# A change to a kernel

A Trainium2 kernel in Tile for eight cores. Each change is traced through the code before it is run; then its result is given, and at the end why.

## The inputs

From the reference program:

~~~python
D_MODEL = 1024
BATCH = 1
SEQ = 2048
DEPTH = 1
HEAD_DIM = 64
D_MIX = D_MODEL
D_ATTN = D_MIX // 2
D_SGU = D_MIX - D_ATTN
N_ATTN_HEADS = D_ATTN // HEAD_DIM
N_SGU_GROUPS = D_SGU // HEAD_DIM
SGU_GROUP_DIM = D_SGU // N_SGU_GROUPS
D_IN_PROJ = 3 * D_ATTN + 2 * D_SGU
DILATED_BRANCHES = ((128, 1), (512, 4), (2048, 16))
SGU_CHUNK = 128
D_FF = 4 * D_MODEL
N_REL_BUCKETS = 32
REL_MAX_DISTANCE = 1024
RMS_EPS = 1e-6
LN_EPS = 1e-5
NEG_INF = -1e30
kernel_name = "hymba_dilated_attn_gmlp_sandwich"
_drawn_inputs = setup_float32
def setup_float32(seed: int = 0) -> dict:
    key = jax.random.key(0)
    ks = jax.random.split(key, 16)
    f32 = jnp.float32
    def nrm(k, shape, scale):
        return jax.random.normal(k, shape, f32) * scale
    def gain(k, shape):
        return 1.0 + 0.05 * jax.random.normal(k, shape, f32)
    return {
        "x": jax.random.normal(ks[0], (BATCH, SEQ, D_MODEL), f32),
        "g_pre_mix": gain(ks[1], (DEPTH, D_MODEL)),
        "w_in": nrm(ks[2], (DEPTH, D_MODEL, D_IN_PROJ), D_MODEL ** -0.5),
        "sgu_ln_g": gain(ks[3], (DEPTH, D_SGU)),
        "sgu_ln_b": nrm(ks[4], (DEPTH, D_SGU), 0.02),
        "sgu_w": nrm(ks[5], (DEPTH, N_SGU_GROUPS, SGU_CHUNK, SGU_CHUNK), SGU_CHUNK ** -0.5),
        "sgu_b": gain(ks[6], (DEPTH, N_SGU_GROUPS, SGU_CHUNK)),
        "w_out": nrm(ks[7], (DEPTH, D_MIX, D_MODEL), D_MIX ** -0.5),
        "g_post_mix": gain(ks[8], (DEPTH, D_MODEL)),
        "g_pre_ffn": gain(ks[9], (DEPTH, D_MODEL)),
        "w_ff1": nrm(ks[10], (DEPTH, D_MODEL, D_FF), D_MODEL ** -0.5),
        "w_ff2": nrm(ks[11], (DEPTH, D_FF, D_MODEL), D_FF ** -0.5),
        "g_post_ffn": gain(ks[12], (DEPTH, D_MODEL)),
        "rel_bias": nrm(ks[13], (N_REL_BUCKETS, N_ATTN_HEADS), 0.5),
    }
def setup_float32(seed=0):
    import zlib
    import numpy as np
    out = dict(_drawn_inputs(seed))
    spreads = {}
    factors = {'sgu_ln_b': 5.746}
    for name, (base, spread) in spreads.items():
        noise = np.random.default_rng([zlib.crc32(name.encode()), seed]).standard_normal(out[name].shape)
        drawn = base * np.exp(spread * noise) if base else spread * noise
        out[name] = __import__('jax').numpy.asarray(drawn.astype(out[name].dtype))
    for name, factor in factors.items():
        out[name] = (out[name] * factor).astype(out[name].dtype)
    return out
def setup_inputs():
    return {k: jnp.asarray(v).astype(jnp.bfloat16) for k, v in setup_float32(0).items()}
~~~

## The kernel

This version passes the check below.

~~~python
import math
import ml_dtypes
import numpy as np
import concourse.bass as bass
from concourse import mybir
from concourse.libnrt import PhysicalAddress, get_fabric
from concourse.replica_groups import logical_to_physical_core_id
BF = mybir.dt.bfloat16
F32 = mybir.dt.float32
I32 = mybir.dt.int32
AF = mybir.ActivationFunctionType
OP = mybir.AluOpType
AX = mybir.AxisListType
ET = mybir.EngineType
SYNC = mybir.DependencyInfo(mybir.DependencyClass.Sync, mybir.DependencyReason.DATA)
NOSYNC = mybir.DependencyInfo(mybir.DependencyClass.NoSync, mybir.DependencyReason.DATA)
G = [list(range(8))]
NEG = -1e30
DILS = (1, 4, 16)
VB = 384
def input_shard_spec():
    seq = ("core_a", "core_b", "hbm")
    return {"x": (None, seq, None), "rel_bias": (None, seq)}
def _bucket(rel):
    n = np.abs(rel)
    nf = np.maximum(n, 1).astype(np.float32)
    large = 8 + (np.log(nf / np.float32(8)) / np.float32(math.log(128.0)) * np.float32(8)).astype(np.int32)
    large = np.minimum(large, 15)
    return np.where(rel > 0, 16, 0) + np.where(n < 8, n, large)
def _onehot():
    oh = np.zeros((32, 2, 3, 129), np.float32)
    for b, d in enumerate(DILS):
        for s in range(2):
            oh[_bucket(np.arange(-64, 65) * (d if s else -d)), s, b, np.arange(129)] = 1.0
    return oh.reshape(32, 774).astype(ml_dtypes.bfloat16)
def kernel(tc, ins, outs):
    nc = tc.nc
    with tc.manual_schedule(engines={ET.PE, ET.SP, ET.DVE, ET.Activation, ET.Pool}):
        _body(tc, nc, ins, outs)
def _body(tc, nc, ins, outs):
    x = ins["x"][0]
    w_in = ins["w_in"][0].rearrange("(k p) c -> p k c", p=128)
    w_out = ins["w_out"][0].rearrange("(k p) c -> p k c", p=128)
    w1 = ins["w_ff1"][0].rearrange("(k p) c -> p k c", p=128)
    w2 = ins["w_ff2"][0].rearrange("(k p) c -> p k c", p=128)
    out = outs[0][0].rearrange("(r i p) c -> p i r c", p=128, i=2)
    ident_d = nc.inline_tensor(np.eye(128).astype(ml_dtypes.bfloat16), name="ident_c")
    flip_d = nc.inline_tensor(np.eye(128)[::-1].astype(ml_dtypes.bfloat16), name="flip_c")
    onehot_d = nc.inline_tensor(_onehot(), name="onehot_c")
    fvec = nc.dram_tensor("fvec", [6, VB], BF)
    mscr = nc.dram_tensor("mscr", [3, 2048], F32)
    with tc.sbuf_pool(name="pers", bufs=1) as P, tc.sbuf_pool(name="wts", bufs=14) as W, \
            tc.psum_pool(name="ps", bufs=4) as PS:
        att = tc.sbuf_pool(name="att", bufs=1)
        A = att.__enter__()
        xt = P.tile([128, 2, 1024], BF, name="xt")
        xv = x.rearrange("(i p) c -> p i c", p=128)
        nc.sync.dma_start(out=xt[:, 0, :], in_=xv[:, 0, :])
        nc.scalar.dma_start(out=xt[:, 1, :], in_=xv[:, 1, :])
        ident = P.tile([128, 128], BF, name="ident")
        nc.sync.dma_start(out=ident[:], in_=ident_d[:, :])
        graw = P.tile([16, 128], BF, name="graw")
        nc.sync.dma_start(out=graw[0:8, :], in_=ins["g_pre_mix"][0].rearrange("(k p) -> k p", p=128))
        nc.sync.dma_start(out=graw[8:16, :], in_=ins["g_pre_ffn"][0].rearrange("(k p) -> k p", p=128))
        def wtile(src, name, shape=(128, 8, 512), after=None):
            t = W.tile(list(shape), BF, name=name, tag="w")
            d = nc.sync.dma_start(out=t[:], in_=src)
            if after is not None:
                tc.add_manual_dep(d.ins, after.ins.name, SYNC, reason="pace")
            return t
        onehot = A.tile([32, 774], BF, name="onehot", tag="vg", bufs=2)
        nc.sync.dma_start(out=onehot[:], in_=onehot_d[:, :])
        rb = P.tile([32, 1], BF, name="rb")
        nc.sync.dma_start(out=rb[:], in_=ins["rel_bias"][:, :])
        wq = wtile(w_in[:, :, 0:512], "wq")
        rbrow = P.tile([1, 32], BF, name="rbrow")
        nc.sync.dma_start(out=rbrow[:], in_=ins["rel_bias"][:, :].rearrange("n o -> o n"))
        wk = wtile(w_in[:, :, 512:1024], "wk")
        wv = wtile(w_in[:, :, 1024:1536], "wv")
        flip = P.tile([128, 128], BF, name="flip")
        nc.sync.dma_start(out=flip[:], in_=flip_d[:, :])
        mhalf = P.tile([128, 1], F32, name="mhalf")
        nc.vector.memset(mhalf[:], -0.5)
        warm = P.tile([128, 1], F32, name="warm")
        nc.scalar.activation(warm[:], mhalf[:], AF.Gelu_apprx_tanh)
        fvs = []
        for z in range(2):
            fv = A.tile([1, 3, VB], BF, name="fv", tag="rc", bufs=2)
            nc.gpsimd.memset(fv[:], NEG)
            fvs.append(fv)
        wz = A.tile([128, 512], BF, name="wz", tag="pT", bufs=6)
        nc.vector.memset(wz[:], 0.0)
        wp = PS.tile([128, 512], F32, name="warm_ps", tag="o")
        for _ in range(14):
            nc.tensor.matmul(wp[:], wz[:, 0:128], wz[:], start=True, stop=True)
        half = P.tile([128, 2], BF, name="half")
        nc.gpsimd.memset(half[:], 0.0)
        nc.gpsimd.memset(half[0:64, 0:1], 1.0)
        nc.gpsimd.memset(half[64:128, 1:2], 1.0)
        def bank(tag, name, dt=F32):
            return PS.tile([128, 512 if dt == F32 else 1024], dt, name=name, tag=tag)
        def st(name, n=1):
            return P.tile([128, n], F32, name=name, tag="small", bufs=32)
        def rstd_of(ssq, d, eps, name, scale=None):
            m = st(name + "m")
            nc.vector.tensor_scalar(m[:], ssq, 1.0 / d if scale is None else scale, eps, OP.mult, OP.add)
            r = st(name + "r")
            nc.gpsimd.tensor_tensor(r[:], m[:], mhalf[:], OP.pow)
            return r
        gT = P.tile([128, 16], F32, name="gT")
        def sumsq(src, nm, dve=False):
            sq = P.tile([128, 1024], BF, name=nm + "sq", tag="junk", bufs=2)
            ss = P.tile([128, 1], F32, name=nm + "ss")
            if dve:
                nc.vector.scalar_tensor_tensor(sq[:], src, 1.0, src, OP.mult, OP.mult, accum_out=ss[:])
            else:
                nc.scalar.activation(sq[:], src, AF.Square, accum_out=ss[:])
            return ss
        def scaled(src, r, nm):
            hn = P.tile([128, 1024], BF, name=nm + "hn", tag="hn", bufs=2)
            for hf in range(2):
                nc.vector.tensor_scalar(hn[:, 512 * hf:512 * hf + 512], src[:, 512 * hf:512 * hf + 512], r[:], None, OP.mult)
            return hn
        def transposed(hn, dstT, goff, nm, i):
            for hf in range(2):
                pt = bank("b", nm + f"pt{hf}", BF)
                for z in range(4):
                    k = 4 * hf + z
                    nc.tensor.transpose(pt[:, z * 128:(z + 1) * 128], hn[:, k * 128:(k + 1) * 128], ident[:])
                for z in range(4):
                    k = 4 * hf + z
                    o = dstT[:, k, i * 128:(i + 1) * 128]
                    if hf:
                        nc.scalar.activation(o, pt[:, z * 128:(z + 1) * 128], AF.Copy, scale=gT[:, goff + k:goff + k + 1])
                    else:
                        nc.vector.tensor_scalar(o, pt[:, z * 128:(z + 1) * 128], gT[:, goff + k:goff + k + 1], None, OP.mult)
        sguT = P.tile([128, 4, 256], BF, name="sguT")
        attnT = P.tile([128, 4, 256], BF, name="attnT")
        band = P.tile([128, 3, 256], BF, name="band")
        b1 = P.tile([128, 16, 16], BF, name="b1")
        b4 = P.tile([128, 4, 64], BF, name="b4")
        b16 = P.tile([128, 128], BF, name="b16")
        if True:
            hT = A.tile([128, 8, 256], BF, name="hT")
            xx = [sumsq(xt[:, i, :], f"n{i}", dve=(i == 1)) for i in range(2)]
            rs = [rstd_of(xx[i][:], 1024, 1e-6, f"n{i}") for i in range(2)]
            hn = [scaled(xt[:, i, :], rs[i], f"n{i}") for i in range(2)]
            t = bank("o", "gT_ps", BF)
            nc.tensor.transpose(t[:, 0:16], graw[:], ident[0:16, 0:16])
            nc.vector.tensor_copy(gT[:], t[:, 0:16])
            for i in range(2):
                transposed(hn[i], hT, 0, f"n{i}", i)
            for z in range(2):
                t = bank("o", f"fv_ps{z}")
                nc.tensor.matmul(t[0:1, 0:387], rb[:], onehot[:, 387 * z:387 * z + 387], start=True, stop=True)
                nc.vector.tensor_copy(fvs[z][:, :, 127:256], t[0:1, 0:387].rearrange("p (b n) -> p b n", b=3))
                nc.gpsimd.dma_start(out=fvec[3 * z:3 * z + 3, :].unsqueeze(0), in_=fvs[z][:])
            sqk = A.tile([64, 8, 2, 256], BF, name="sqk", tag="s8")
            sv = A.tile([64, 8, 256], BF, name="sv", tag="s4")
            qk = A.tile([128, 2, 2048], BF, name="qk")
            vT = A.tile([64, 2048], BF, name="vT", tag="r4")
            vaug = A.tile([128, 3, 16, 128], BF, name="vaug")
            nc.gpsimd.memset(qk[64:128, :, :], 0.0)
            nc.gpsimd.memset(vaug[:, :, :, 64:128], 1.0)
            nc.gpsimd.dma_start(out=band[:], in_=bass.AP(fvec, 0, [[1, 128], [VB, 3], [1, 256]]))
            def proj(w, which):
                for pr in range(2):
                    t = bank("b", f"pj{which}{pr}")
                    for u in range(2):
                        m = 2 * pr + u
                        for k in range(8):
                            nc.tensor.matmul(t[:, u * 256:(u + 1) * 256], w[:, k, m * 128:(m + 1) * 128], hT[:, k, :],
                                             start=(k == 0), stop=(k == 7))
                    for par in range(2):
                        h0 = 4 * pr + par
                        o = sqk[:, h0:h0 + 3:2, which, :] if which < 2 else sv[:, h0:h0 + 3:2, :]
                        src = t[64 * par:64 * par + 64, :].rearrange("p (u n) -> p u n", u=2)
                        if pr:
                            nc.scalar.activation(o, src, AF.Copy, scale=0.125 if which == 0 else 1.0)
                        elif which == 0:
                            nc.vector.tensor_scalar(o, src, 0.125, None, OP.mult)
                        else:
                            nc.vector.tensor_copy(o, src)
            proj(wq, 0)
            proj(wk, 1)
            qkr = qk[0:64].rearrange("p i (r f) -> p i r f", r=8)
            with tc.collective(replica_groups=G, shared_outs=[qkr, vT[:]], sems=2) as cc:
                inc = cc.remote_dma_broadcast_einops(qkr, sqk[:], remote_sem=cc.sems[0],
                                                     rearrange="R p S i f -> S p i R f")
                wzv = wtile(w_in[:, :, 2048:2560], "wzv")
                wzu = wtile(w_in[:, :, 1536:2048], "wzu")
                proj(wv, 2)
                cc.wait_inc(cc.sems[0], inc, acquire=[qkr])
                inc2 = cc.remote_dma_broadcast_einops(vT[:].rearrange("p (r f) -> p r f", r=8), sv[:],
                                                      remote_sem=cc.sems[1], rearrange="R p S f -> S p R f")
                trig = cc.last_trigger
                cc.wait_inc(cc.sems[1], inc2, acquire=[vT[:]])
            wsraw = A.tile([128, 8, 128], BF, name="wsraw")
            d = nc.sync.dma_start(out=wsraw[:], in_=ins["sgu_w"][0].rearrange("g t s -> t g s"))
            tc.add_manual_dep(d.ins, trig.ins.name, SYNC, reason="pace")
            lng = A.tile([128, 512], BF, name="lng")
            nc.sync.dma_start(out=lng[:], in_=ins["sgu_ln_g"][0].partition_broadcast(128))
            lnb = A.tile([128, 512], BF, name="lnb")
            nc.sync.dma_start(out=lnb[:], in_=ins["sgu_ln_b"][0].partition_broadcast(128))
            bst = A.tile([128, 4, 128], BF, name="bst")
            sb4 = ins["sgu_b"][0].rearrange("(p h) t -> h p t", h=2)
            for h in range(2):
                nc.sync.dma_start(out=bst[64 * h:64 * h + 64, :, :], in_=sb4[h].partition_broadcast(64))
            gpm = P.tile([128, 1024], BF, name="gpm")
            gpf = P.tile([128, 1024], BF, name="gpf")
            wo = [None, None]
            wo[1] = wtile(w_out[:, 4:8, :], "wo1", (128, 4, 1024))
            wo[0] = wtile(w_out[:, 0:4, :], "wo0", (128, 4, 1024))
            nc.sync.dma_start(out=gpm[:], in_=ins["g_post_mix"][0].partition_broadcast(128))
            w1t = [wtile(w1[:, :, 512 * j:512 * j + 512], f"w1_{j}") for j in range(2)]
            q, kk = qk[:, 0, :], qk[:, 1, :]
            sq = A.tile([128, 2048], BF, name="sqn", tag="s8")
            nc.scalar.activation(sq[0:64, 0:1024], q[0:64, 0:1024], AF.Square)
            nc.vector.tensor_tensor(sq[64:128, :], kk[0:64, :], kk[0:64, :], OP.mult)
            nc.vector.tensor_tensor(sq[0:64, 1024:2048], q[0:64, 1024:2048], q[0:64, 1024:2048], OP.mult)
            vn = []
            def layer_norm(i):
                vg = vgs[i]
                bs = st(f"bs{i}", 6)
                nc.vector.bn_stats(bs[:], vg[:])
                mv = st(f"mv{i}", 2)
                nc.vector.bn_aggr(mv[:], bs[:])
                r = rstd_of(mv[:, 1:2], 1, 1e-5, f"ln{i}")
                v = A.tile([128, 512], BF, name=f"vn{i}")
                nc.vector.tensor_scalar(v[:], vg[:], mv[:, 0:1], r[:], OP.subtract, OP.mult)
                nc.gpsimd.tensor_tensor(v[:], v[:], lng[:], OP.mult)
                nc.gpsimd.tensor_tensor(v[:], v[:], lnb[:], OP.add)
                vn.append(v)
            vgs = []
            for i in range(2):
                if i == 1:
                    t = bank("b", "nrm")
                    for j in range(16):
                        nc.tensor.matmul(t[:, 2 * j:2 * j + 2], sq[:, 128 * j:128 * j + 128], half[:], start=True, stop=True)
                    mx = P.tile([128, 2], BF, name="mxn")
                    nc.vector.tensor_reduce(mx[:], t[:, 0:32].rearrange("p (j w) -> p w j", w=2), AX.X, OP.max)
                t = bank("b", f"zv{i}")
                for k in range(8):
                    nc.tensor.matmul(t[:], hT[:, k, i * 128:(i + 1) * 128], wzv[:, k, :], start=(k == 0), stop=(k == 7))
                vg = A.tile([128, 512], F32, name="vg", tag="vg", bufs=2)
                nc.scalar.activation(vg[:], t[:], AF.Gelu_apprx_tanh)
                vgs.append(vg)
                if i == 0:
                    layer_norm(0)
                if i == 0:
                    t = bank("o", "bn14")
                    nc.tensor.matmul(t[:], flip[:], band[:, 0:2, :], start=True, stop=True)
                    t2 = bank("o", "bn16")
                    nc.tensor.matmul(t2[:, 0:128], flip[:], band[:, 2, 64:192], start=True, stop=True)
                    nc.scalar.activation(b1[:].rearrange("p (r c) a -> p r c a", r=4),
                                         t[:, 0:256].rearrange("p (a c r) -> p r c a", c=4, r=4), AF.Copy)
                    nc.scalar.activation(b4[:], t[:, 256:512].rearrange("p (a c) -> p c a", c=4), AF.Copy)
                    nc.vector.tensor_copy(b16[:], t2[:, 0:128])
            q16 = q.rearrange("p (a r) -> p r a", r=16)
            k16 = kk.rearrange("p (a r) -> p r a", r=16)
            k4 = kk.rearrange("p (l r) -> p r l", r=4)
            qr = q.rearrange("p (a c r) -> p r c a", c=4, r=4)
            v16 = vT[:].rearrange("p (a r) -> p r a", r=16)
            v4 = vT[:].rearrange("p (l r) -> p r l", r=4)
            v1 = vT[:].rearrange("p (j i) -> p j i", j=16)
            flag = P.tile([1, 1], I32, name="flag")
            m2 = P.tile([1, 4], F32, name="m2")
            nc.vector.tensor_reduce(m2[:, 2:3], rbrow[:], AX.X, OP.max, apply_absolute_value=True)
            t = bank("b", "nrmT", BF)
            for w in range(2):
                nc.tensor.transpose(t[0:1, 128 * w:128 * w + 128], mx[:, w:w + 1], ident[:])
            nc.vector.tensor_reduce(m2[:, 0:2], t[0:1, 0:256].rearrange("p (w n) -> p w n", w=2), AX.X, OP.max)
            nc.vector.tensor_scalar(m2[:, 3:4], m2[:, 0:1], m2[:, 1:2], 900.0, OP.mult, OP.is_gt)
            nc.vector.scalar_tensor_tensor(flag[:], m2[:, 2:3], 8.0, m2[:, 3:4], OP.is_gt, OP.max)
            def vtrans(b):
                t = bank("b", f"vt{b}", BF)
                for j in range(16):
                    src = v1[:, j, :] if b == 0 else v16[:, j, :] if b == 2 else v4[:, j // 4, 128 * (j % 4):128 * (j % 4) + 128]
                    nc.tensor.transpose(t[:, 64 * j:64 * j + 64], src, ident[0:64, 0:64])
                nc.vector.tensor_copy(vaug[:, b, :, 0:64], t[:].rearrange("p (j d) -> p j d", d=64))
            uT = A.tile([128, 4, 256], BF, name="uT")
            def zu(pr):
                t = bank("b", f"zu{pr}")
                for u in range(2):
                    m = 2 * pr + u
                    for k in range(8):
                        nc.tensor.matmul(t[:, u * 256:(u + 1) * 256], wzu[:, k, m * 128:(m + 1) * 128], hT[:, k, :],
                                         start=(k == 0), stop=(k == 7))
                nc.scalar.activation(uT[:, 2 * pr:2 * pr + 2, :], t[:].rearrange("p (u n) -> p u n", u=2), AF.Gelu_apprx_tanh)
            zu(0)
            nc.scalar.preload_act_table_set("natural_log_exp_and_others")
            for b in range(3):
                vtrans(b)
            fl = nc.values_load(flag[0:1, 0:1], engines=[ET.PE, ET.DVE, ET.Pool])
            with tc.If(fl > 0):
                bn = A.tile([128, 3, 256], BF, name="bn", tag="rc", bufs=2)
                nc.gpsimd.dma_start(out=bn[:], in_=bass.AP(fvec, 3 * VB, [[1, 128], [VB, 3], [1, 256]]))
                mst = A.tile([128, 3, 16], F32, name="mst", tag="rc", bufs=2)
                q1 = q.rearrange("p (j i) -> p j i", j=16)
                q4 = q.rearrange("p (l r) -> p r l", r=4)
                def maxes(qs, ks, bias, width, o, nm):
                    t = bank("b", nm)
                    n = len(qs)
                    tv = t[:].rearrange("p (u w) -> p u w", u=n)[:, :, 0:width]
                    for u in range(n):
                        nc.tensor.matmul(tv[:, u, :], qs[u], ks[u], start=(u == 0), stop=False, skip_group_check=True)
                    for u, bt in enumerate(bias):
                        nc.tensor.matmul(tv if len(bias) == 1 else tv[:, u, :], flip[:], bt, start=False, stop=True,
                                         skip_group_check=True)
                    nc.vector.tensor_reduce(o, tv, AX.X, OP.max)
                def pairs(qv, kv, nt, b, j0):
                    L = 128 * nt
                    for j in range(1, nt - 1, 2):
                        maxes([qv(j), qv(j + 1)], [kv[:, 128 * z - 64:128 * z + 192] for z in (j, j + 1)],
                              [bn[:, b, :].unsqueeze(1).broadcast_to([128, 2, 256])], 256, mst[:, b, j0 + j:j0 + j + 2],
                              f"mp{b}_{j0}_{j}")
                    maxes([qv(0), qv(nt - 1)], [kv[:, 0:192], kv[:, L - 192:L]], [bn[:, b, 64:256], bn[:, b, 0:192]], 192,
                          mst[:, b, j0:j0 + nt:nt - 1], f"me{b}_{j0}")
                pairs(lambda j: q1[:, j, :], kk, 16, 0, 0)
                for r4 in range(4):
                    pairs(lambda j: q4[:, r4, 128 * j:128 * j + 128], k4[:, r4, :], 4, 1, 4 * r4)
                    rs = range(4 * r4, 4 * r4 + 4)
                    maxes([q16[:, r, :] for r in rs], [k16[:, r, :] for r in rs],
                          [bn[:, 2, 64:192].unsqueeze(1).broadcast_to([128, 4, 128])], 128, mst[:, 2, 4 * r4:4 * r4 + 4], f"m16_{r4}")
                wr = [mscr[0].rearrange("(j i) -> i j", j=16), mscr[1].rearrange("(j i r) -> i r j", r=4, j=4),
                      mscr[2].rearrange("(i j) -> i j", j=16)]
                for b in range(3):
                    src = mst[:, b, :] if b != 1 else mst[:, 1, :].rearrange("p (r j) -> p r j", r=4)
                    nc.gpsimd.dma_start(out=wr[b], in_=src)
                m3 = A.tile([128, 3, 128], F32, name="m3", tag="rc", bufs=2)
                for b in range(3):
                    nc.gpsimd.dma_start(out=m3[64:80, b, :], in_=mscr[b].rearrange("(a r) -> r a", r=16))
                mj = A.tile([128, 128], BF, name="mj", tag="rc", bufs=2)
                rr = slice(64, 80)
                nc.vector.tensor_tensor(m3[rr, 0], m3[rr, 0], m3[rr, 1], OP.max)
                nc.vector.tensor_tensor(mj[rr], m3[rr, 0], m3[rr, 2], OP.max)
                nc.vector.tensor_tensor(q[rr].rearrange("p (a r) -> p a r", r=16),
                                        mj[rr].unsqueeze(2).broadcast_to([16, 128, 16]),
                                        ident[rr, 64:80].unsqueeze(1).broadcast_to([16, 128, 16]), OP.mult)
                nc.vector.memset(kk[rr], -1.0)
            so = A.tile([64, 8, 256], BF, name="so", tag="s4")
            so_t = so[:].rearrange("p s (a c r) -> p r c s a", c=4, r=4)
            o_ps = [bank("o", f"o{r}") for r in range(4)]
            ov = [o[:].rearrange("p (c a) -> p c a", c=4) for o in o_ps]
            def scores(parts, n, name, dve=False):
                t = bank("b", name)
                for z, (ks, qs, c0, shp, bt) in enumerate(parts):
                    o = t[:, c0:c0 + int(np.prod(shp))]
                    if len(shp) == 2:
                        o = o.rearrange("p (c a) -> p c a", c=shp[0])
                    elif len(shp) == 3:
                        o = o.rearrange("p (r c a) -> p r c a", r=shp[0], c=shp[1])
                    nc.tensor.matmul(o, ks, qs, start=(z == 0), stop=dve, skip_group_check=True)
                for z, (ks, qs, c0, shp, bt) in enumerate(parts):
                    if bt is None:
                        continue
                    m = int(np.prod(bt.shape[1:]))
                    if not dve:
                        nc.tensor.matmul(t[:, c0:c0 + m], ident[:], bt, start=False, stop=True, skip_group_check=True)
                    elif len(bt.shape) == 3:
                        tv = t[:, c0:c0 + m].rearrange("p (u a) -> p u a", u=bt.shape[1])
                        nc.vector.tensor_tensor(tv, tv, bt, OP.add)
                p = A.tile([128, 512], BF, name="p_" + name, tag="pT", bufs=6)
                nc.scalar.activation(p[:, 0:n], t[:, 0:n], AF.Exp)
                return p
            def task1(jp):
                parts, pv, c0 = [], [], 0
                for j in (2 * jp, 2 * jp + 1):
                    lo, hi = max(0, 8 * j - 4), min(128, 8 * j + 12)
                    wl, m = lo - (8 * j - 4), hi - lo
                    parts.append((kk[:, 128 * j:128 * j + 128], qr[:, :, :, lo:hi], c0, (4, 4, m), b1[:, :, wl:wl + m]))
                    pv.append((j, lo, hi, c0, 16 * m))
                    c0 += 16 * m
                p = scores(parts, c0, f"s1_{jp}")
                def emit():
                    for j, lo, hi, s0, n in pv:
                        for r4 in range(4):
                            nc.tensor.matmul(ov[r4][:, :, lo:hi], vaug[:, 0, j, :],
                                             p[:, s0 + n // 4 * r4:s0 + n // 4 * (r4 + 1)].rearrange("p (c a) -> p c a", c=4),
                                             start=(j == 0), stop=False, skip_group_check=True)
                return emit
            def task16(r4):
                parts = [(k16[:, 4 * c + r4, :], q16[:, 4 * c + r4, :], 128 * c, (128,),
                          b16[:].unsqueeze(1).broadcast_to([128, 4, 128]) if c == 0 else None) for c in range(4)]
                p = scores(parts, 512, f"s16_{r4}", dve=True)
                def emit():
                    for c in range(4):
                        nc.tensor.matmul(o_ps[r4][:, 128 * c:128 * c + 128], vaug[:, 2, 4 * c + r4, :],
                                         p[:, 128 * c:128 * c + 128], start=False, stop=False, skip_group_check=True)
                return emit
            def task4(r4, jp):
                parts, pv, c0 = [], [], 0
                for j in (2 * jp, 2 * jp + 1):
                    lo, hi = max(0, 32 * j - 16), min(128, 32 * j + 48)
                    wl, m = lo - (32 * j - 16), hi - lo
                    parts.append((k4[:, r4, 128 * j:128 * j + 128], qr[:, r4, :, lo:hi], c0, (4, m), b4[:, :, wl:wl + m]))
                    pv.append((j, lo, hi, c0, 4 * m))
                    c0 += 4 * m
                p = scores(parts, c0, f"s4_{r4}{jp}")
                def emit():
                    for j, lo, hi, s0, n in pv:
                        nc.tensor.matmul(ov[r4][:, :, lo:hi], vaug[:, 1, 4 * r4 + j, :],
                                         p[:, s0:s0 + n].rearrange("p (c a) -> p c a", c=4),
                                         start=False, stop=(j == 3), skip_group_check=True)
                    if jp == 1:
                        rc = A.tile([64, 512], F32, name=f"rc{r4}", tag="rc", bufs=2)
                        nc.scalar.activation(rc[:], o_ps[r4][64:128, :], AF.Ln)
                        nc.scalar.activation(rc[:], rc[:], AF.Exp, scale=-1.0)
                        nc.vector.tensor_tensor(so_t[:, r4], o_ps[r4][0:64, :].rearrange("p (c s a) -> p c s a", c=4, s=8),
                                                rc[:].rearrange("p (c s a) -> p c s a", c=4, s=8), OP.mult)
                return emit
            tasks = []
            for r4 in range(4):
                tasks += [(task1, (2 * r4,)), (task1, (2 * r4 + 1,)), (task16, (r4,))]
            for r4 in range(4):
                tasks += [(task4, (r4, 0)), (task4, (r4, 1))]
            mxs = A.tile([128, 4, 256], BF, name="mxs")
            def ws_transpose():
                wsT = A.tile([128, 8, 128], BF, name="wsT")
                t = bank("b", "wsT_ps", BF)
                for g in range(8):
                    nc.tensor.transpose(t[:, g * 128:(g + 1) * 128], wsraw[:, g, :], ident[:])
                nc.vector.tensor_copy(wsT[:].rearrange("p g t -> p (g t)"), t[:])
                return wsT
            def mixing(i, tag):
                ts = slice(i * 128, (i + 1) * 128)
                for pr in range(2):
                    t = bank(tag, f"mx{i}{pr}")
                    for u in range(2):
                        p = 2 * pr + u
                        nc.tensor.matmul(t[:, u * 256:(u + 1) * 256], vn[i][:, p * 128:(p + 1) * 128],
                                         wsT[:, 2 * p:2 * p + 2, :], start=True, stop=True)
                    tv = t[:].rearrange("p (u h n) -> p h u n", u=2, h=2)
                    for h in range(2):
                        hs = slice(64 * h, 64 * h + 64)
                        nc.vector.tensor_tensor(mxs[hs, 2 * pr:2 * pr + 2, ts], tv[hs, h], bst[hs, 2 * pr:2 * pr + 2, :], OP.add)
                nc.vector.tensor_tensor(sguT[:, 0:2, ts], mxs[:, 0:2, ts], uT[:, 0:2, ts], OP.mult)
            pend = []
            for n, (f, a) in enumerate(tasks):
                if n == 3:
                    layer_norm(1)
                if n == 15:
                    wsT = ws_transpose()
                if n == 17:
                    mixing(0, "b")
                pend.append(f(*a))
                if n >= 3:
                    pend.pop(0)()
            for e in pend:
                e()
            ra = A.tile([64, 8, 256], BF, name="ra", tag="r4")
            with tc.collective(replica_groups=G, shared_outs=[ra[:]], sems=1) as cc:
                inc = cc.remote_dma_broadcast_einops(ra[:], so[:], remote_sem=cc.sems[0], rearrange="R p S f -> S p R f")
                trig = cc.last_trigger
                cc.wait_inc(cc.sems[0], inc, acquire=[ra[:]])
            w1t += [wtile(w1[:, :, 512 * j:512 * j + 512], f"w1_{j}", after=trig if j == 2 else None) for j in range(2, 8)]
            nc.sync.dma_start(out=gpf[:], in_=ins["g_post_ffn"][0].partition_broadcast(128))
            mixing(1, "o")
            zu(1)
            nc.vector.tensor_tensor(sguT[:, 2:4], mxs[:, 2:4], uT[:, 2:4], OP.mult)
            nc.vector.tensor_copy(attnT[0:64], ra[:, 0:8:2, :])
            nc.vector.tensor_copy(attnT[64:128], ra[:, 1:8:2, :])
        att.__exit__(None, None, None)
        w2t = [wtile(w2[:, 4 * j:4 * j + 4, :], f"w2_{j}", (128, 4, 1024)) for j in range(8)]
        with tc.sbuf_pool(name="ffn", bufs=1, reuse_waits="tile") as F:
            x1 = F.tile([128, 2, 1024], BF, name="x1")
            h2T = F.tile([128, 8, 256], BF, name="h2T")
            def times(bank_, g, h, nm):
                y = F.tile([128, 512], BF, name=nm + "y", tag="y", bufs=4)
                nc.vector.tensor_tensor(y[:], bank_[:], g[:, 512 * h:512 * h + 512], OP.mult)
                return y
            def squares(banks, g, nm, scale=None):
                ss = st(nm + "ss", 2)
                ys = []
                for h in range(2):
                    sq = P.tile([128, 1024], BF, name=nm + "sq", tag="junk", bufs=2)
                    nc.scalar.activation(sq[:, 0:512], banks[h][:], AF.Square, accum_out=ss[:, h:h + 1])
                    if h == 0:
                        ys.append(times(banks[h], g, h, nm))
                s1 = st(nm + "s1")
                nc.vector.tensor_tensor(s1[:], ss[:, 0:1], ss[:, 1:2], OP.add)
                r = rstd_of(s1[:], 1024, 1e-6, nm, scale)
                ys.append(times(banks[1], g, 1, nm))
                return r, ys
            def residual(r, ys, res, dst, nm):
                for h in range(2):
                    cs = slice(512 * h, 512 * h + 512)
                    nc.vector.scalar_tensor_tensor(dst[:, cs], ys[h][:], r[:], res[:, cs], OP.mult, OP.add)
            mb = [[bank("b", f"mo{i}{h}") for h in range(2)] for i in range(2)]
            for i, ks in ((0, (4, 5)), (1, (4, 5)), (0, (6, 7)), (1, (6, 7)), (0, (0, 1, 2, 3)), (1, (0, 1, 2, 3))):
                for k in ks:
                    src = sguT if k >= 4 else attnT
                    for h in range(2):
                        nc.tensor.matmul(mb[i][h][:], src[:, k % 4, i * 128:(i + 1) * 128],
                                         wo[k // 4][:, k % 4, 512 * h:512 * h + 512], start=(k == 4), stop=(k == 3))
            fhs = [F.tile([128, 32, 128], BF, name="fh", tag="fh", bufs=2) for _ in range(2)]
            def ff1(i, cs):
                for c4 in cs:
                    t = bank("b", f"f1_{i}{c4}")
                    for u in range(4):
                        for k in range(8):
                            nc.tensor.matmul(t[:, u * 128:(u + 1) * 128], w1t[c4][:, k, u * 128:(u + 1) * 128],
                                             h2T[:, k, i * 128:(i + 1) * 128], start=(k == 0), stop=(k == 7))
                    rl = F.tile([128, 512], F32, name="rl", tag="rl", bufs=2)
                    nc.vector.tensor_scalar(rl[:], t[:], 0.0, None, OP.max)
                    nc.scalar.activation(fhs[i][:, 4 * c4:4 * c4 + 4, :].rearrange("p u n -> p (u n)"), rl[:], AF.Square)
            def post_mix(i):
                r, ys = squares(mb[i], gpm, f"pm{i}")
                residual(r, ys, xt[:, i, :], x1[:, i, :], f"pm{i}")
            def row_factor(i):
                sq = P.tile([128, 1024], BF, name=f"xq{i}", tag="junk", bufs=2)
                ss = st(f"xs{i}")
                nc.scalar.activation(sq[:], x1[:, i, :], AF.Square, accum_out=ss[:])
                m = st(f"xm{i}")
                nc.vector.tensor_scalar(m[:], ss[:], 1.0 / 1024, 1e-6, OP.mult, OP.add)
                rf = P.tile([128, 2], F32, name=f"rf{i}")
                nc.vector.reciprocal(rf[:, 0:1], m[:])
                nc.vector.scalar_tensor_tensor(rf[:, 1:2], rf[:, 0:1], 1.0 / 1024, rf[:, 0:1], OP.mult, OP.mult)
                return rf
            post_mix(0)
            transposed(x1[:, 0, :], h2T, 8, "m0", 0)
            post_mix(1)
            ff1(0, (0, 1))
            transposed(x1[:, 1, :], h2T, 8, "m1", 1)
            ff1(0, (2,))
            rfs = [row_factor(i) for i in range(2)]
            gps = F.tile([128, 1024], F32, name="gps")
            nc.vector.tensor_scalar(gps[:], gpf[:], rfs[0][:, 0:1], None, OP.mult)
            x1r = F.tile([128, 2, 512], BF, name="x1r")
            gpr = F.tile([128, 512], BF, name="gpr")
            rfr = F.tile([128, 2, 2], F32, name="rfr")
            for z in range(2):
                zs = slice(64 * z, 64 * z + 64)
                for b in range(2):
                    nc.gpsimd.dma_start(out=x1r[zs, b, :], in_=x1[64 * b:64 * b + 64, 1, 512 * z:512 * z + 512])
                    nc.gpsimd.dma_start(out=rfr[zs, b, :], in_=rfs[1][64 * b:64 * b + 64, :])
                nc.gpsimd.dma_start(out=gpr[zs, :], in_=ins["g_post_ffn"][0][512 * z:512 * z + 512].partition_broadcast(64))
            pair = F.tile([128, 128], F32, name="pair")
            for z in range(2):
                nc.gpsimd.tensor_tensor(pair[:, 64 * z:64 * z + 64], ident[:, 0:64], ident[:, 64:128], OP.add)
            ff1(0, range(3, 8))
            ff1(1, range(8))
            gprs = F.tile([128, 2, 512], F32, name="gprs")
            for b in range(2):
                nc.vector.tensor_scalar(gprs[:, b, :], gpr[:], rfr[:, b, 0:1], None, OP.mult)
            fab = get_fabric()
            pieces = [[(0, 512), (512, 1024)], [(0, 512)], [(0, 256), (256, 512)]]
            gas = [[W.tile([128, 8, 512], BF, name=f"ga{j}{p}", tag="w") for p in range(2 if j == 0 else 1)] for j in range(3)]
            for g in gas[0] + gas[1] + gas[2]:
                nc.gpsimd.memset(g[:], 0.0)
            out_b = outs[0][0].rearrange("(r i b t) (z c) -> i b z t r c", r=8, i=2, b=2, z=2)
            with tc.collective(replica_groups=G, shared_outs=[g[:] for g in gas[0] + gas[1] + gas[2]], sems=5) as cc:
                def to_rank0(j, y2, base):
                    dst = [(gas[0][p][:] if j == 0 else gas[j][0][:, :, a:b]) for p, (a, b) in enumerate(pieces[j])]
                    for arm in tc.SwitchCoreId([ET.Pool], n=128):
                        me = arm.logical % 8
                        pa = PhysicalAddress.from_phys(logical_to_physical_core_id(arm.logical - me, arm.node_id_4), node_id=arm.node_id_4)
                        m = fab.get_dma_mask(arm.pa.rid, int(arm.pa.se_id), pa.rid, int(pa.se_id))
                        for p, (a, b) in enumerate(pieces[j]):
                            cc.remote_dma(dst[p][:, me, :], y2[:, a:b], remote_sem=cc.sems[base + p], pid=pa.pnc,
                                          routing_id=pa.rid, dma_engine_mask=m)
                    for p, (a, b) in enumerate(pieces[j]):
                        for arm in tc.SwitchCoreId([ET.Pool], n=128):
                            if arm.logical % 8 == 0:
                                cc.wait_inc(cc.sems[base + p], 16 * 4 + 8 * 4, acquire=[dst[p]])
                        if j == 0:
                            (nc.sync, nc.scalar)[p].dma_start(out=out[:, 0, :, a:b], in_=dst[p])
                        else:
                            for z in range(2):
                                (nc.sync, nc.scalar)[z].dma_start(out=out_b[1, j - 1, z, :, :, a:b], in_=dst[p][64 * z:64 * z + 64])
                fb = [bank("o", f"f2_0{h}") for h in range(2)]
                for h in range(2):
                    for f in range(32):
                        nc.tensor.matmul(fb[h][:], fhs[0][:, f, :], w2t[f // 4][:, f % 4, 512 * h:512 * h + 512],
                                         start=(f == 0), stop=(f == 31))
                y2 = F.tile([128, 1024], BF, name="y2", tag="y2", bufs=1)
                rf, yf = squares(fb, gps, "pf0", rfs[0][:, 1:2])
                residual(rf, yf, x1[:, 0, :], y2[:], "pf0")
                to_rank0(0, y2, 0)
                for b in range(2):
                    fb = bank("o", f"f2_1{b}")
                    for f in range(32):
                        for z in range(2):
                            nc.tensor.matmul(fb[64 * z:64 * z + 64, :], fhs[1][:, f, 64 * b:64 * b + 64],
                                             w2t[f // 4][:, f % 4, 512 * z:512 * z + 512],
                                             start=(f == 0), stop=(f == 31), skip_group_check=True)
                    ss = st(f"pb{b}")
                    sq = P.tile([128, 1024], BF, name=f"pbq{b}", tag="junk", bufs=2)
                    nc.scalar.activation(sq[:, 0:512], fb[:], AF.Square, accum_out=ss[:])
                    sp = bank("b", f"sp{b}")
                    nc.tensor.matmul(sp[:, 0:1], pair[:], ss[:], start=True, stop=True)
                    r = rstd_of(sp[:, 0:1], 1024, 1e-6, f"pb{b}", rfr[:, b, 1:2])
                    y = F.tile([128, 512], BF, name=f"yb{b}", tag="y", bufs=4)
                    nc.vector.tensor_tensor(y[:], fb[:], gprs[:, b, :], OP.mult)
                    y3 = F.tile([128, 512], BF, name=f"y3{b}", tag="y3", bufs=2)
                    nc.vector.scalar_tensor_tensor(y3[:], y[:], r[:], x1r[:, b, :], OP.mult, OP.add)
                    to_rank0(1 + b, y3, 2 + b)
~~~

## The check

Each version is built for the chip and then run in the instruction-level simulator with its race detector on. The run must end, and the outputs must be finite and agree with the reference within bounds. A version can fail by a data race, a semaphore race, a deadlock, NaN or inf, wrong values, a read of memory that it has not written, or a refusal by the build. The simulator fills memory that was never written with NaN and refuses most reads of bytes that still belong to an earlier tile. Tile gives a tile its slot at its first write; tiles of one tag take their slots in the order in which the code first writes them, while other ready work may be reordered; a deadlock over slots is found when the kernel is built.

## Change 1, to the kernel above

~~~diff
--- before.py
+++ after.py
@@ -47,7 +47,7 @@
     ident_d = nc.inline_tensor(np.eye(128).astype(ml_dtypes.bfloat16), name="ident_c")
     flip_d = nc.inline_tensor(np.eye(128)[::-1].astype(ml_dtypes.bfloat16), name="flip_c")
     onehot_d = nc.inline_tensor(_onehot(), name="onehot_c")
-    fvec = nc.dram_tensor("fvec", [6, VB], BF)
+    fvec = nc.dram_tensor("fvec", [3, VB], BF)
     mscr = nc.dram_tensor("mscr", [3, 2048], F32)
     with tc.sbuf_pool(name="pers", bufs=1) as P, tc.sbuf_pool(name="wts", bufs=14) as W, \
             tc.psum_pool(name="ps", bufs=4) as PS:
@@ -154,7 +154,11 @@
                 t = bank("o", f"fv_ps{z}")
                 nc.tensor.matmul(t[0:1, 0:387], rb[:], onehot[:, 387 * z:387 * z + 387], start=True, stop=True)
                 nc.vector.tensor_copy(fvs[z][:, :, 127:256], t[0:1, 0:387].rearrange("p (b n) -> p b n", b=3))
-                nc.gpsimd.dma_start(out=fvec[3 * z:3 * z + 3, :].unsqueeze(0), in_=fvs[z][:])
+            for b in range(3):
+                a = fvs[0][0:1, b, 0:256]
+                rows = [list(z) for z in a.ap]
+                nc.gpsimd.dma_start(out=band[:, b, :].unsqueeze(0), in_=bass.AP(a.tensor, a.offset, [rows[0], [1, 128], [1, 256]]))
+            nc.gpsimd.dma_start(out=fvec[:, :].unsqueeze(0), in_=fvs[1][:])
             sqk = A.tile([64, 8, 2, 256], BF, name="sqk", tag="s8")
             sv = A.tile([64, 8, 256], BF, name="sv", tag="s4")
             qk = A.tile([128, 2, 2048], BF, name="qk")
@@ -162,7 +166,6 @@
             vaug = A.tile([128, 3, 16, 128], BF, name="vaug")
             nc.gpsimd.memset(qk[64:128, :, :], 0.0)
             nc.gpsimd.memset(vaug[:, :, :, 64:128], 1.0)
-            nc.gpsimd.dma_start(out=band[:], in_=bass.AP(fvec, 0, [[1, 128], [VB, 3], [1, 256]]))
             def proj(w, which):
                 for pr in range(2):
                     t = bank("b", f"pj{which}{pr}")
@@ -188,7 +191,8 @@
                 inc = cc.remote_dma_broadcast_einops(qkr, sqk[:], remote_sem=cc.sems[0],
                                                      rearrange="R p S i f -> S p i R f")
                 wzv = wtile(w_in[:, :, 2048:2560], "wzv")
-                wzu = wtile(w_in[:, :, 1536:2048], "wzu")
+                wzu = W.tile([128, 8, 512], BF, name="wzu", tag="w")
+                nc.sync.dma_start(out=wzu[:, :, 0:256], in_=w_in[:, :, 1536:1792])
                 proj(wv, 2)
                 cc.wait_inc(cc.sems[0], inc, acquire=[qkr])
                 inc2 = cc.remote_dma_broadcast_einops(vT[:].rearrange("p (r f) -> p r f", r=8), sv[:],
@@ -208,6 +212,7 @@
                 nc.sync.dma_start(out=bst[64 * h:64 * h + 64, :, :], in_=sb4[h].partition_broadcast(64))
             gpm = P.tile([128, 1024], BF, name="gpm")
             gpf = P.tile([128, 1024], BF, name="gpf")
+            nc.sync.dma_start(out=wzu[:, :, 256:512], in_=w_in[:, :, 1792:2048])
             wo = [None, None]
             wo[1] = wtile(w_out[:, 4:8, :], "wo1", (128, 4, 1024))
             wo[0] = wtile(w_out[:, 0:4, :], "wo0", (128, 4, 1024))
@@ -294,7 +299,7 @@
             fl = nc.values_load(flag[0:1, 0:1], engines=[ET.PE, ET.DVE, ET.Pool])
             with tc.If(fl > 0):
                 bn = A.tile([128, 3, 256], BF, name="bn", tag="rc", bufs=2)
-                nc.gpsimd.dma_start(out=bn[:], in_=bass.AP(fvec, 3 * VB, [[1, 128], [VB, 3], [1, 256]]))
+                nc.gpsimd.dma_start(out=bn[:], in_=bass.AP(fvec, 0, [[1, 128], [VB, 3], [1, 256]]))
                 mst = A.tile([128, 3, 16], F32, name="mst", tag="rc", bufs=2)
                 q1 = q.rearrange("p (j i) -> p j i", j=16)
                 q4 = q.rearrange("p (l r) -> p r l", r=4)
~~~

### Trace

1. The diff, hunk by hunk.
   - `fvec` shrinks from `[6, VB]` to `[3, VB]` (DRAM, 384 bf16 a row).
   - The per-z store of `fvs[z]` to `fvec` goes. Three GpSimd DMAs now copy SBUF `fvs[0]` (tag "rc") straight to SBUF `band[:, b, :]`, and one stores `fvs[1]` to all of `fvec`.
   - The old `band` load from `fvec` at offset 0 goes.
   - `wzu` is allocated by hand (tag "w"), and only columns 0:256 are loaded at the old place.
   - Columns 256:512 of `wzu` are loaded on sync after the `bst` DMAs.
   - The `bn` load in the `If` moves from offset `3 * VB` to 0.

2. `fvec` bounds. The store `fvec[:, :].unsqueeze(0)` has shape 1 x 3 x 384, as does `fvs[1][:]`. The `bn` read `[[1, 128], [VB, 3], [1, 256]]` reaches 127 + 2·384 + 255 = 1150, and the last element is 1151. Row contents: z=1 formerly sat at rows 3 to 5 and was read at `3 * VB`; it now sits at rows 0 to 2 and is read at 0. The data is the same, and the store to the same DRAM tensor precedes the load. Both offsets agree.

3. The source of the new band DMAs. `a = fvs[0][0:1, b, 0:256]` starts at offset 384·b. `rows[0]` is the partition entry with count 1, followed by `[1, 128]` and `[1, 256]`. Do the overlapping windows leave the row?
   - b=0: 0 to 127 + 255 = 382.
   - b=1: 384 to 766.
   - b=2: 768 to 1150; the tile row ends at 1151.
   
   Every element has a writer: `nc.gpsimd.memset(fv[:], NEG)` covers 0 to 383 of each row, and the `tensor_copy` then sets 127:256. A repeated source is allowed; the Trainium skill (DMA: Bandwidth & Descriptors) forbids repeats only in a destination. Later steps stay inside partition 0, as intended. The source is sound. Window p starts at p, which matches the old `[1, 128]` step in `fvec`, so the intended Hankel layout is kept.

4. The destination of the same DMAs. `band` is `[128, 3, 256]`, so a partition row is 768 bf16. `band[:, b, :]` has the pattern [row, 128], [1, 256]. `.unsqueeze(0)` puts a size-1 dim in front, giving shape 1 x 128 x 256 to match the source. Which dim now carries the partitions? Dim 0 has count 1, and dim 1 steps one whole partition 128 times. The same page says that the DGE takes the partition of an SBUF-side pattern from dim 0 only and applies later steps inside that partition's row, and that such a DMA builds and runs but lands in unrelated bytes. Its exemption is a destination walked through a DGE shape register; no printed line sets one up.

5. Does an existing line have this form? The removed store also used `unsqueeze(0)`, but on `fvec`, a DRAM tensor, which has no partitions. The old band load wrote `out=band[:]`, with 128 partitions in dim 0. So this destination is the first SBUF one whose partitions sit in dim 1. By the rule, for b=0 run 0 lands on partition 0, elements 0 to 255. Run 1 lands at element 768 of partition 0, which is past the end of `band`'s row. Run 64 is at 49152 elements, 98304 bytes on. Run 127 starts at 97536 elements, 195072 bytes past the start. b=1 and b=2 repeat this, shifted by 256 and 512 elements. Partitions 1 to 127 of `band` get nothing.

6. Who else writes `band`? The old `nc.gpsimd.dma_start(out=band[:], ...)` is deleted, and no memset covers it. The first readers are `nc.tensor.matmul(t[:], flip[:], band[:, 0:2, :], ...)` and the `bn16` matmul on `band[:, 2, 64:192]`. Both take all 128 partitions. On the reading of step 4, 127 of them were never written. Whether the builder folds away the leading size-1 dim, which would restore the layout, is not shown in the printed lines.

7. Ordering around the new DMAs. The `tensor_copy` into `fvs[0]` precedes them in the code, and Tile adds the DVE-to-DMA wait. The neighbours on GpSimd are the earlier `pow` ops and the later `memset` of `qk` and `vaug`. Can a DMA wait on something behind it in that queue? The copies need the `fv` memset, issued long before, and PE's `fv_ps` matmul; neither depends on the `qk` memset. There is no cycle. The "rc" slots are next taken by `bn` and `mst`, and Tile's release waits for these DMAs as readers.

8. The split of `wzu`. `zu(0)` takes m = 0, 1, i.e. columns 0:256, loaded inside the collective block. `zu(1)` takes m = 2, 3, i.e. columns 256:512, loaded from `w_in[:, :, 1792:2048]`; 1536 + 256 = 1792, so the columns match. `zu(1)` stands after the `ra` collective, and its DMA is issued much earlier, so the write precedes the read in the code and Tile orders them.

9. Slots of tag "w". The first write of `wzu` stays after `wzv` and before `wo1`, so it is still the fifth of 14 and nothing shifts. The release still comes after `zu(1)`, as before. Could the second load hang behind `wsraw`, which waits on `trig`? `trig` belongs to the `vT` broadcast, which needs `proj(wv, 2)` and `sv`, not `wzu`. The sync queue advances.

10. Weighing. The shrunken `fvec`, the source windows and the `wzu` split all close. The open place is `out=band[:, b, :].unsqueeze(0)`, whose partition dim is not leading. By the stated rule the fault is certain on every schedule: accesses run past `band`'s row, and the `flip` matmuls read partitions that nothing wrote. A refusal at build is the next likeliest form. A pass would need the size-1 dim to be folded before lowering. The forecast is an access out of bounds or a read of unwritten memory, held with moderate confidence.

Verdict before the run: it reads memory that it has not written, or goes out of bounds (chance of passing: 42 in 100).

### Result

The version was refused by the build.

~~~text
ValueError: I-232: neuron-cc cannot compile the DMA traced at kernel.py:192. Its destination access pattern on band_162 is [[1, 1], [768, 128], [1, 256]] ([step, count] in elements, after Bass reshaped it to match the other side), starting at element 0. Dim 0 has a step of 1, but dim 0 on SB visits partitions, which are 768 elements apart in this tensor. To stay inside one partition, make that partition dim 0 with a count of 1 and put the steps in later dims, for example tile[p : p + 1, :].rearrange("o (a b) -> o a b", b=...). To visit several partitions, step a multiple of 768 elements, or issue one DMA for each step of dim 0.
~~~

## Trying a fix

Step 4 found it. The refused `[[1, 1], [768, 128], [1, 256]]` is `band[:, b, :].unsqueeze(0)` at `b` = 0, with 768 = 3·256. The patch gives each `band` partition its own copy. Other `unsqueeze(0)` destinations are in DRAM.

~~~diff
--- before.py
+++ after.py
@@ -155,8 +155,6 @@
                 nc.tensor.matmul(t[0:1, 0:387], rb[:], onehot[:, 387 * z:387 * z + 387], start=True, stop=True)
                 nc.vector.tensor_copy(fvs[z][:, :, 127:256], t[0:1, 0:387].rearrange("p (b n) -> p b n", b=3))
-            for b in range(3):
-                a = fvs[0][0:1, b, 0:256]
-                rows = [list(z) for z in a.ap]
-                nc.gpsimd.dma_start(out=band[:, b, :].unsqueeze(0), in_=bass.AP(a.tensor, a.offset, [rows[0], [1, 128], [1, 256]]))
+            for p in range(128):
+                nc.gpsimd.dma_start(out=band[p:p + 1, :, :], in_=fvs[0][0:1, :, p:p + 256])
             nc.gpsimd.dma_start(out=fvec[:, :].unsqueeze(0), in_=fvs[1][:])
             sqk = A.tile([64, 8, 2, 256], BF, name="sqk", tag="s8")
~~~

Both sides become 1 x 3 x 256 with one partition in dim 0. The last source window ends at 127 + 256 = 383, inside `VB` = 384, and the 128 destinations fill `band` without overlap. `fvec` stays at three rows and `wzu` stays split. The new risk is the count: 128 Pool DMAs, whose completions the `flip` matmuls must collect. The build stopped before the `wzu` split ran, so a hidden fault there remains possible, though the trace closes it. Chance of passing: 85 in 100.

The patched version passed the check.

The patched version built and passed the simulator's check, which bears out the dim 0 fault; it was not run on a chip. The patch cures it and keeps the smaller `fvec`, the direct copy and the `wzu` split, none of them tested alone. It gives up three copies for 128 on the Pool queue. That count is the price of this patch: from `fvec` in DRAM, where dim 0 may step 1, the old line filled `band` with one DMA.

## Why change 1 failed

The rule comes from the message: dim 0 of this DMA's SBUF access pattern visits partitions, so here it must step by a whole number of the tensor's rows, or be the partition dim itself with a count of 1. The skill page on DMA likewise takes the partition from dim 0 only. Before the change, `out=band[:]` had the 128 partitions in dim 0, and `unsqueeze(0)` stood only on `fvec`, in DRAM.

The page's example of a pattern that builds and runs, `(k p) f -> p k f`, keeps a step of one row in dim 0; here dim 0 steps 1 element.

The trace in hindsight. Steps 4 and 5 found the place and computed the pattern correctly. The false turn is in step 10, which made a build refusal only "the next likeliest form" and forecast an access out of bounds or a read of unwritten memory. Step 4 took the skill page's "builds and runs" at its word, and steps 5 and 6 went on to trace bytes, though no program exists to write them.

Step 4 noted the count of dim 0 and did not ask for its step, which is what the message refuses. That is checkable when the DMA is traced, before any read. The skill page on SBUF reports that the compiler refuses an illegal partition step in dim 0 for compute operands, a hint that step 4 did not weigh.

Step 6's doubt whether the builder folds the leading dim is answered by the message: after reshaping, the dim of count 1 still stands in front. The other counts hold: sources ending at 382, 766 and 1150, and `wzu` at 1536 + 256 = 1792. The pass of the patched version showed no second fault.

To carry over. When a DMA to or from SBUF gains an `unsqueeze(0)` to match the other side's shape, write out its [step, count] list: dim 0 must still be the tensor's partition dim, or the build can refuse it, as it did here. The same call on a DRAM tensor is harmless, since DRAM has no partitions.
